# A change to a kernel

A Trainium2 kernel in raw Bass. Each change is traced through the code before it is run; then its result is given, and at the end why.

## The inputs

From the reference program:

~~~python
D_MODEL = 2048
BATCH = 1
SEQ = 256
DEPTH = 1
HEAD_DIM = 128
N_HEADS_DSA = 8
N_HEADS_MOBA = 8
KV_LATENT = 256
IDX_HEADS = 16
IDX_DIM = 64
DSA_TOPK_MAX = 256
MOBA_BLOCK = 256
MOBA_TOPK_MAX = 3
N_MEM = 256
N_HEADS_MEM = 4
D_FF = -(-8 * D_MODEL // (3 * 256)) * 256
ATTN_Q_BLOCK = 128
MOBA_Q_BLOCK = 64
DSA_WIDTH = N_HEADS_DSA * HEAD_DIM
MOBA_WIDTH = N_HEADS_MOBA * HEAD_DIM
MEM_WIDTH = N_HEADS_MEM * HEAD_DIM
SPLIT_SIZES = (DSA_WIDTH, KV_LATENT, IDX_HEADS * IDX_DIM, IDX_DIM, IDX_HEADS,
               MOBA_WIDTH, MOBA_WIDTH, MOBA_WIDTH, D_MODEL, D_MODEL)
IN_WIDTH = sum(SPLIT_SIZES)
ALPHA = (2.0 * DEPTH) ** 0.25
BETA = (8.0 * DEPTH) ** -0.25
LN_EPS = 1e-5
CHUNK = 64
Q_BLOCK = 128
N_HEADS = 4
BRANCH_W = N_HEADS * HEAD_DIM
N_BRANCH = 3
LEFT_CHUNKS = 8
BAND = (LEFT_CHUNKS + 1) * CHUNK
MAX_REL = 128
N_REL = 2 * MAX_REL + 1
QKVG_COLS = N_BRANCH * 4 * BRANCH_W
IN_COLS = QKVG_COLS + N_HEADS + N_BRANCH * D_MODEL
EPS = 1e-6
NEG = -1e30
def setup_inputs(seed=0):
    out = dict(first_inputs(seed))
    for name, value in second_inputs(seed + 1).items():
        if name != "x":
            out[name + "_2"] = value
    return out
def setup_inputs(seed=0):
    import zlib
    import numpy as np
    out = dict(_drawn_inputs(seed))
    spreads = {}
    factors = {'b_gate': 8.0,
     'kv_norm_g': 8.0,
     'idx_k_norm_g': 8.0,
     'idx_k_norm_b': 8.0,
     'norm_g_2': 7.067,
     'b_f_2': 64.0,
     'b_gate_2': 8.0,
     'qk_norm_g_2': 8.0}
    for name, (base, spread) in spreads.items():
        noise = np.random.default_rng([zlib.crc32(name.encode()), seed]).standard_normal(out[name].shape)
        drawn = base * np.exp(spread * noise) if base else spread * noise
        out[name] = __import__('jax').numpy.asarray(drawn.astype(out[name].dtype))
    for name, factor in factors.items():
        out[name] = (out[name] * factor).astype(out[name].dtype)
    return out
~~~

## The kernel

This version passes the check below. Parts that the changes do not touch are left out, as marked.

~~~python
from contextlib import ExitStack, contextmanager
import concourse.bass as bass
from concourse import mybir
F32 = mybir.dt.float32
F32R = mybir.dt.float32r
ACT = mybir.ActivationFunctionType
ALU = mybir.AluOpType
AX = mybir.AxisListType
ds = bass.ds
P = 128
S = 256
R = S // P
D = 2048
KT = D // P
HD = 128
NB = 512
# ... lines 17 to 20 left out
H_DSA, H_MOBA, H_MEM, H_B2 = 8, 8, 4, 4
# ... lines 22 to 33 left out
CW = P + S
TILE_COLS = ((0, P), (P, CW))
# ... lines 36 to 50 left out
G_FFN = (
    G_UV + H_DSA * HD // NB + 2 * 4 * (KT // GK + 8 // GK) + 4 * KT // GK
# ... lines 53 to 55 left out
N_GROUPS = (
    G_UV + H_DSA * HD // NB + 2 * 4 * (KT // GK + 8 // GK) + 4 * KT // GK
# ... lines 58 to 61 left out
FED_MEM = ({0: 0, 2: 1, 4: 2, 6: 3}, {0: 4, 2: 5, 4: 6, 6: 7})
FED_X = ({5: 0, 6: 1}, {j: j + 2 for j in range(6)})
FED_UP_2 = ({}, {}, {0: 0}, {0: 1}, {0: 2, 1: 3, 2: 4, 3: 5, 4: 6, 5: 7})
# ... lines 65 to 71 stand in the diff
        self.engine, self.per, self.local, self.loop_at = engine, per, {}, None
        self.base = {name: 1 for names in TOKENS.values() for name in names}
    def value(self, name, back=0):
        fixed = self.base.get(name, 0) + self.local.get(name, 0) - back
        if self.loop_at is None:
            return fixed
        i, key = self.loop_at
        step = self.per.get((key, name), 0)
        assert fixed > 0 or step == 0 or self.per.get("counting"), (key, name, fixed)
        return fixed + i * step if step else fixed
    def next(self, name, n=1):
        self.local[name] = self.local.get(name, 0) + n
        return self.value(name)
    def mark(self, mark, name):
        self.per[("mark", mark)] = self.value(name)
    def at(self, mark):
        return self.per.get(("mark", mark), 1)
    @contextmanager
    def loop(self, eng, name, n):
        for k, v in self.local.items():
            self.base[k] = self.base.get(k, 0) + v
        self.local = {}
        key = (self.engine, name)
        with eng.Fori(0, n) as i:
            self.loop_at = (i, key)
            yield i
        self.loop_at = None
        for k, v in self.local.items():
            if self.per.get("counting"):
                self.per[(key, k)] = v
            assert self.per[(key, k)] == v
            self.base[k] = self.base.get(k, 0) + n * v
        self.local = {}
# ... lines 105 to 111 left out
    return not isinstance(value, int) or value > 0
def two_blocks(nc, a, out, per):
    ctx = ExitStack()
# ... lines 115 to 120 stand in the diff
                sems[name] = ctx.enter_context(nc.semaphore("s_" + name))
            return sems[name]
        stage = sb("stage", [P, SLOTS, GK, NB])
# ... lines 124 to 129 left out
        ident = sb("ident", [P, P])
        ones = sb("ones", [P, P])
        causal = sb("causal", [P, CW])
# ... lines 133 to 142 stand in the diff
        qk_g = sb("qk_g", [P, 4])
        bf_v = sb("bf_v", [P, H_B2])
        logf = sb("logf", [P, R, H_B2])
        f_a = sb("f_a", [P, R, H_B2])
        f_b = sb("f_b", [P, R, H_B2])
        c_q = sb("c_q", [P, R, H_B2])
# ... lines 149 to 158 left out
        rsum = sb("rsum", [P, R])
        rinv = sb("rinv", [P, R])
        shift = sb("shift", [P, 8])
# ... lines 162 to 170 stand in the diff
            ("relu_s", [P, CW], F32),
            ("score", [P, CW], F32),
            ("lat_nat", [P, R, LAT], F32),
# ... lines 174 to 176 left out
            ("bias_d", [P, CW], F32),
            ("bias_m", [P, CW], F32),
# ... lines 179 to 183 left out
        (kd_t,) = shared(("kd_t", [P, H_DSA, S], F32))
        bias4 = sb("bias4", [P, H_B2, CW], F32)
        silu_g = sb("silu_g", [P, R, NB], F32)
        upto = sb("upto", [P, R, S], F32)
        wf = sb("wf", [P, KT, H_B2], F32)
# ... lines 189 to 194 stand in the diff
            ("qi_t", [P, IDX_H // 2, S], F32), ("qd_t", [P, H_DSA, S], F32),
            ("oh", [P, H_DSA, S], F32R), ("ol", [P, H_DSA, S], F32R), ("gate_a", [P, R, D], F32))
        (_, _, v_dsa) = shared(
            ("pad1", [P, 2 * H_MOBA, S], F32), ("pad2", [P, R, H_MOBA * HD], F32),
            ("v_dsa", [P, R, H_DSA * HD], F32))
        (_, uk_nat, wk_hi, wk_lo) = shared(
            ("pad_uk", [P, 6 * 8 * S], F32), ("uk_nat", [P, H_DSA, LAT], F32),
            ("wk_hi", [P, 2, H_DSA * HD], F32R), ("wk_lo", [P, 2, H_DSA * HD], F32R))
        (_, gate_b) = shared(("pad", [P, 3 * 8 * S], F32), ("gate_b", [P, R, D], F32))
        x_res = sb("x_res", [P, R, D])
        (mem_nat, mem_hl, kmem_t, vmem) = shared(
            ("mem_nat", [P, R, D], F32), ("mem_hl", [P, KT, 2, S], F32R),
            ("kmem_t", [P, H_MEM, S], F32), ("vmem", [P, R, H_MEM * HD], F32))
# ... lines 208 to 210 left out
        (_, more_stage, more_hi, more_lo) = shared(
            ("pad_more", [P, 32 * S], F32), ("more_stage", [P, MORE, GK, NB], F32),
            ("more_hi", [P, MORE, GK, NB], F32R), ("more_lo", [P, MORE, GK, NB], F32R))
        (q2_t, k2_t, v2, s2_t, y_h, y_l, gate2, merged2) = shared(
            ("q2_t", [P, H_B2, S], F32), ("k2_t", [P, H_B2, S], F32), ("v2", [P, R, BR_W], F32),
            ("s2_t", [P, H_B2, S], F32), ("y_h", [P, H_B2, S], F32R), ("y_l", [P, H_B2, S], F32R),
            ("gate2", [P, R, D], F32), ("merged2", [P, R, D], F32))
# ... lines 218 to 221 left out
        ps = ctx.enter_context(nc.psum_tensor("b_ps", [P, 8, NB], F32))
        ACC, TP, SC, AUX, PT, OT = 0, 2, 4, 5, 6, 7
# ... lines 224 to 237 left out
        def flat(x):
            return x.rearrange("p a n -> p (a n)")
# ... lines 240 to 250 left out
        def _(sp):
# ... lines 252 to 300 left out
            for j in range(KT // GK):
                group(a["w_out"], j * GK * P, NB)
                if j == 1:
                    sp.wait_ge(sem("tp_free"), c.at("fed"))
# ... lines 305 to 333 left out
            for b in range(3):
                sp.wait_ge(sem("tile_out1"), c.at(f"final{b}"))
                sp.dma_start(out[:, b * NB:(b + 1) * NB].rearrange("(r p) n -> p r n", p=P),
                             x_res[:, :, b * NB:(b + 1) * NB]).then_inc(sem("out"), 16)
            for r in range(R):
                sp.wait_ge(sem(f"tile_out{r}"), c.at(f"last{r}"))
# ... lines 340 to 342 left out
        def _(pool):
# ... lines 344 to 348 left out
            pool.memset(ident[:, :], 0.0).then_inc(sem("pool_step"), 1)
            pool.wait_ge(sem("pool_step"), c.next("pool_step"))
# ... lines 351 to 355 left out
            pool.memset(ones[:, :], 1.0).then_inc(sem("pool_step"), 1)
            pool.wait_ge(sem("pool_step"), c.next("pool_step"))
            pool.memset(causal[:, :], 0.0).then_inc(sem("pool_step"), 1)
            pool.wait_ge(sem("pool_step"), c.next("pool_step"))
            pool.memset(strict_t[:, :], 0.0).then_inc(sem("pool_step"), 1)
            pool.wait_ge(sem("pool_step"), c.next("pool_step"))
            pool.memset(lower[:, :], 1.0).then_inc(sem("pool_step"), 1)
            pool.wait_ge(sem("pool_step"), c.next("pool_step"))
            pool.iota(bias_m[:, 0:P], pattern=[[1, P]], base=0, channel_multiplier=-1,
                      allow_small_or_imprecise_dtypes=True).then_inc(sem("pool_step"), 1)
            pool.wait_ge(sem("pool_step"), c.next("pool_step"))
            pool.iota(bias_m[:, P:CW], pattern=[[1, S]], base=-P, channel_multiplier=-1,
                      allow_small_or_imprecise_dtypes=True).then_inc(sem("pool_step"), 1)
            pool.wait_ge(sem("pool_step"), c.next("pool_step"))
            for t, (lo, hi) in enumerate(TILE_COLS):
                pool.affine_select(out=causal[:, lo:hi], in_=causal[:, lo:hi], compare_op=ALU.is_ge,
                                   fill=NEG, base=t * P, pattern=[[-1, hi - lo]], channel_multiplier=1)\
                    .then_inc(sem("pool_step"), 1)
                pool.wait_ge(sem("pool_step"), c.next("pool_step"))
                pool.affine_select(out=bias_m[:, lo:hi], in_=bias_m[:, lo:hi], compare_op=ALU.is_ge,
                                   fill=NEG, base=t * P, pattern=[[-1, hi - lo]], channel_multiplier=1)\
                    .then_inc(sem("pool_step"), 1)
                pool.wait_ge(sem("pool_step"), c.next("pool_step"))
            for t, (lo, hi) in enumerate(((0, S), (S, CW))):
                pool.affine_select(out=strict_t[:, lo:hi], in_=strict_t[:, lo:hi], compare_op=ALU.is_gt,
                                   fill=NEG, base=0, pattern=[[1, hi - lo]], channel_multiplier=-1)\
                    .then_inc(sem("pool_step"), 1)
                pool.wait_ge(sem("pool_step"), c.next("pool_step"))
            pool.affine_select(out=lower[:, :], in_=lower[:, :], compare_op=ALU.is_ge, fill=0.0,
                               base=0, pattern=[[-1, P]], channel_multiplier=1).then_inc(sem("pool_step"), 1)
            pool.wait_ge(sem("pool_step"), c.next("pool_step"))
# ... lines 387 to 391 left out
            for edge, at in ((row[:, 0:side], side), (row[:, side + 2 * MAX_REL + 1:], side + 2 * MAX_REL)):
                pool.tensor_copy(edge, row[:, at:at + 1].to_broadcast([H_B2, side])).then_inc(sem("pool_step"), 1)
                pool.wait_ge(sem("pool_step"), c.next("pool_step"))
            load(ext, row, "ext")
            pool.wait_ge(sem("heads_out"), c.at("q_idx"))
# ... lines 397 to 399 left out
            load(uk_nat[:, :, :], a["w_uk"].rearrange("(h p) c -> p h c", p=HD), "uk")
            with c.loop(pool, "qk_m", 3) as i:
                pool.wait_ge(sem("idx_done"), c.next("idx_done", 4))
                pool.tensor_copy(qi_st[:, :, :], qi_t[:, ds(i * 2 + 2, 2), :]).then_inc(sem("qi_staged"), 1)
            def stage_heads(name, n, q_src, v_src):
                with c.loop(pool, name, n) as i:
                    pool.wait_ge(sem("s_done"), i + c.at(name + "s"))
# ... lines 407 to 412 stand in the diff
                    for r in range(R):
                        pool.wait_ge(sem(f"tile_out{r}"), i + tiles + 1)
                        ins = pool.tensor_tensor(merged[:, r, cols], merged[:, r, cols], gate[:, r, cols], ALU.add)
                    ins.then_inc(sem("summed"), 1)
                    c.next("summed")
# ... lines 418 to 425 stand in the diff
            c.mark("summed1", "summed")
            pool.wait_ge(sem("tile_out1"), c.at("merged"))
            load(vec_a[:, :], rows(a["ln_g"][0, :]), "vec")
            load(vec_b[:, :], rows(a["ln_b"][0, :]), "vec")
            pool.wait_ge(sem("tp_free"), c.at("fed"))
# ... lines 431 to 441 left out
            pool.memset(upto[:, :, :], 1.0).then_inc(sem("pool_step"), 1)
            pool.wait_ge(sem("pool_step"), c.next("pool_step"))
            for t in range(R):
                pool.affine_select(out=upto[:, t, :], in_=upto[:, t, :], compare_op=ALU.is_ge, fill=0.0,
                                   base=-t * P, pattern=[[1, S]], channel_multiplier=-1).then_inc(sem("pool_step"), 1)
                pool.wait_ge(sem("pool_step"), c.next("pool_step"))
# ... lines 448 to 450 left out
            def centre_scale(n, r):
                x = x_res[:, r, n * NB:(n + 1) * NB]
                pool.tensor_scalar(x, x, mv[:, r, 0:1], rstd[:, r:r + 1], ALU.subtract, ALU.mult)\
                    .then_inc(sem("pool_step"), 1)
                c.next("pool_step")
            def weigh(n, r):
                cols = slice(n * NB, (n + 1) * NB)
                x = x_res[:, r, cols]
                pool.tensor_tensor(x, x, vec_a[:, cols], ALU.mult).then_inc(sem("pool_step"), 1)
                pool.wait_ge(sem("pool_step"), c.next("pool_step"))
                return pool.tensor_tensor(x, x, vec_b[:, cols], ALU.add)
            for m in range(3):
                if m == 0:
                    pool.wait_ge(sem("norm_ready"), 1)
                    for n in (2, 3):
                        for r in range(R):
                            centre_scale(n, r)
                        for r in range(R):
                            pool.wait_ge(sem("pool_step"), c.value("pool_step"))
# ... lines 470 to 472 left out
                else:
                    if m == 1:
                        for g in range(G_FFN, G_FFN + 2):
                            slot, _ = slot_of(g)
                            pool.wait_ge(sem("hi"), g + 1)
# ... lines 478 to 490 left out
                    pool.wait_ge(sem("pool_step"), third)
# ... lines 492 to 495 left out
                    pool.wait_ge(sem("tp_done"), c.at(f"turned{m}"))
                    if m == 1:
                        pool.wait_ge(sem("tile_out1"), c.at("first_hidden"))
# ... lines 499 to 505 left out
                elif m == 1:
                    for n in range(4):
                        dst, src = ((vec_a, a["ln_g"]), (vec_b, a["ln_b"]))[n // 2]
                        cols = slice(n % 2 * D // 2, (n % 2 + 1) * D // 2)
                        pool.wait_ge(sem("tile_out1"), c.at("first_hidden") + 2 * n + 1)
                        load(dst[:, cols], rows(src[2, cols]), "vec")
            load(vec_a[:, :], rows(a["b_gate_2"][0, 0:D]), "vec")
            pool.wait_ge(sem("ext"), 32)
# ... lines 514 to 520 stand in the diff
                if n == 0:
                    pool.wait_ge(sem("s_read"), c.at("forget"))
                    pool.wait_ge(sem("tile_out1"), c.at("ups0") + 4)
                    for h in range(H_B2):
                        for lo, hi in TILE_COLS:
# ... lines 526 to 529 left out
                else:
                    merge(f"merge{n}", merged2, gate2, c.at(f"ups{n}"))
                    c.mark(f"summed_b{n}", "summed")
        @block.tensor
        def _(pe):
            c = Counts("pe", per)
            mm, T = nc.tensor.matmul, nc.tensor.transpose
            def group(kt, first, last, hi, lo, n=NB):
                slot, _ = slot_of(c.base.get("g", 0) + c.local.get("g", 0))
# ... lines 539 to 577 left out
            def heads_block(banks, hl, hook=None, before=None):
                others = c.value("heads_out")
                for j in range(KT // GK):
                    if before:
                        before(j)
                    slot, _ = slot_of(c.value("g"))
# ... lines 584 to 586 left out
                        pe.wait_ge(sem("hi"), 1)
# ... lines 588 to 659 left out
            def feed_normed(m, hook=None):
# ... lines 661 to 684 left out
                for j in range(2, KT // GK):
# ... lines 686 to 690 left out
                        feed_batch(x_res, j + 2)
                    if hook:
# ... lines 693 to 721 stand in the diff
            pe.wait_ge(sem("ident"), 1)
            def x_landed(t):
# ... lines 724 to 784 left out
            def keys_dsa(b):
                others = c.value("heads_out")
                for n, bank in enumerate(KEYS_DSA):
# ... lines 788 to 792 left out
                    for ct in range(2):
                        ins = mm(ps[:, bank, 0:S], wk_lo[:, ct, cols], lat_hi[:, ct, :], start=False, stop=ct == 1)
# ... lines 795 to 802 left out
            for b in range(H_DSA * HD // NB):
                keys_dsa(b)
                weights(kts=GK, hi=lat_hi, lo=lat_lo)
            pe.wait_ge(sem("heads_out"), c.value("heads_out"))
# ... lines 807 to 820 stand in the diff
            with c.loop(pe, "dsa", 4) as i:
                weights(hook=two_heads(i, kd_t))
            def last_head_at(group_):
                def before(j):
                    if j == group_:
                        pe.wait_ge(sem("o_free"), c.value("o_free"))
                return before
            with c.loop(pe, "up_a", 4):
                weights(kts=8, hi=oh, lo=ol, before=last_head_at(3))
            km_t = qkm_t[:, H_MOBA:, :]
            with c.loop(pe, "moba", 4) as i:
# ... lines 832 to 835 left out
            def merged_by(mark, n):
                pe.wait_ge(sem("summed"), max(1, c.at(mark) - D // NB + n + 1))
# ... lines 838 to 878 left out
            def mem_scores(h):
# ... lines 880 to 882 left out
                ins.then_inc(sem("s_done"), 1)
                c.next("s_read")
            def mem_turn(h):
# ... lines 886 to 890 left out
                ins.then_inc(sem("t_done"), 1)
            def mem_heads(j):
                if j == 2:
                    pe.wait_ge(sem("tp_free"), c.value("tp_free"))
                    pe.wait_ge(sem("heads_out"), c.value("heads_out"))
                    pe.wait_ge(sem("s_read"), c.value("s_read"))
                    pe.wait_ge(sem("o_free"), c.value("o_free"))
# ... lines 898 to 905 left out
                elif j == 6:
                    pe.wait_ge(sem("s_read"), c.value("s_read"))
# ... lines 908 to 910 left out
            for kt in range(2):
                pe.wait_ge(sem(f"tile_out{kt}"), c.value(f"tile_out{kt}"))
                for h in range(H_MEM):
                    if kt == 0:
                        pe.wait_ge(sem("pt_ready"), c.next("pt_ready"))
                    ins = mm(mem_out[h], vmem[:, kt, h * HD:(h + 1) * HD],
                             mem_pt[h][:, kt * S:(kt + 1) * S], start=kt == 0, stop=kt == 1)
                    if kt == 1:
                        ins.then_inc(sem("o_done"), 1)
                        c.next("o_free")
            for b in range(4):
                def merged_heads(j):
                    if b == 0:
                        pe.wait_ge(sem("o_free"), c.value("o_free", 2 - 2 * j))
# ... lines 925 to 956 left out
            for n in range(3):
# ... lines 958 to 994 left out
                pe.wait_ge(sem("tp_free"), c.value("tp_free"))
                with c.loop(pe, f"branch{n}", 4) as i:
# ... lines 997 to 1007 stand in the diff
                            pe.wait_ge(sem("s_read"), c.value("s_read"))
                            for t, (lo, hi) in enumerate(((0, S), (S, CW))):
                                ins = mm(ps[:, SC, lo:hi], q_st[:, t * P:(t + 1) * P],
                                         q2_t[:, ds(i, 1), t * P:S], start=True, stop=True)
                            ins.then_inc(sem("s_done"), 1)
                            c.next("s_read")
                        if j == 3:
                            pe.wait_ge(sem("p_ready"), c.next("p_ready"))
                            mm(ps[:, PT, 0:S], lower[:, :], aux_b[:, 0:S], start=True, stop=False)
                            mm(ps[:, PT, P:S], ones[:, :], aux_b[:, S:CW], start=False, stop=True)
                            mm(ps[:, PT, S:CW], lower[:, :], aux_b[:, S:CW], start=True, stop=True)\
# ... lines 1019 to 1025 stand in the diff
                        for b in range(2):
                            weights(kts=4, hi=y_h, lo=y_l, before=last_head_at(1))
                else:
# ... lines 1029 to 1035 left out
        def _(act):
# ... lines 1037 to 1049 left out
                   .then_inc(sem("hi"), 1)
# ... lines 1051 to 1074 left out
            def heads_rest(banks, dst, grouped=True):
                for n, bank in enumerate(banks):
# ... lines 1077 to 1080 left out
                    act.activation(dst[:, n, :], ps[:, bank, S:2 * S], ACT.Copy).then_inc(sem("heads_rest"), 1)
            def heads_of(b):
                dst, at = (qi_t, b) if b < 2 else (qd_t, b - 2) if b < 4 else (qkm_t, b - 4)
# ... lines 1084 to 1112 left out
            def feed_normed(m, scale=None, hook=None):
# ... lines 1114 to 1131 left out
                for t in (2, 3):
                    act.wait_ge(sem("tp_done"), c.next("tp_done"))
                    for k, at in enumerate(columns(t)):
                        act.activation(nat[:, t - 2, k * S:(k + 1) * S], ps[:, bank_of(t, True), k * S:(k + 1) * S],
                                       ACT.Identity, bias=ln_bc[:, m - 1, at], scale=ln_gc[:, m - 1, at])                            .then_inc(sem("act_step"), 1)
                        c.next("act_step")
                    act.wait_ge(sem("act_step"), c.value("act_step"))
                    act.activation(x_hi[:, 2 * t:2 * t + 2, :], nat[:, t - 2, :].rearrange("p (k s) -> p k s", k=2),
                                   ACT.Copy).then_inc(sem("hi_t"), 1)
# ... lines 1141 to 1155 left out
            def exps():
                act.wait_ge(sem("nmax"), c.next("nmax"))
                c.next("s_read")
                for t, (lo, hi) in enumerate(TILE_COLS):
                    ins = act.activation(logits[:, 0, lo:hi], logits[:, 0, lo:hi], ACT.Exp,
                                         bias=nmax[:, t:t + 1], accum_out=rsum[:, t:t + 1])
                ins.then_inc(sem("exp_done"), 1)
# ... lines 1163 to 1169 stand in the diff
            src = a["w_in"][0:GK * P, C_QIDX:C_QIDX + NB].rearrange("(t p) n -> p t n", p=P)
            act.dma_start(stage[:, 0, :, :], src).then_inc(sem("landed0"), 16)
            for name in TOKENS["act"]:
# ... lines 1173 to 1179 left out
            for _ in range(AHEAD):
# ... lines 1181 to 1194 left out
            for b in range(4):
                def index_pair(j):
                    if j in (0, 4):
                        for dst, bank in ((relu_s[:, :], AUX), (aux_b[:, 0:CW], OT)):
                            act.wait_ge(sem("idx_done"), c.next("idx_done"))
                            if c.value("relu_used", 1) > 0:
                                act.wait_ge(sem("relu_used"), c.value("relu_used", 1))
                            act.activation(dst, ps[:, bank, 0:CW], ACT.Relu).then_inc(sem("idx_read"), 1)
# ... lines 1203 to 1205 left out
            for b in range(2):
                def latent_hi(j):
                    if b == 0 and j == 0:
                        act.activation(lat_hi, lat_t[:, :, :], ACT.Copy).then_inc(sem("lat_hi"), 1)
# ... lines 1210 to 1220 left out
            c.mark("v_dsa", "tile_out1")
# ... lines 1222 to 1283 left out
            def mem_exps(h):
# ... lines 1285 to 1289 left out
                ins.then_inc(sem("s_read"), 1)
                c.next("s_read")
            def mem_probs(h):
                act.wait_ge(sem("t_done"), c.next("t_done"))
                act.activation(mem_pt[h], ps[:, MEM_PT[h], :], ACT.Copy).then_inc(sem("pt_ready"), 1)
            def mem_upper(h):
                act.wait_ge(sem("o_done"), c.next("o_done"))
                act.activation(om_h[:, h, :], mem_out[h], ACT.Copy).then_inc(sem("oh_done"), 1)
            def mem_heads(j):
                if j == 2:
                    act.wait_ge(sem("t_done"), c.value("t_done"))
# ... lines 1301 to 1345 left out
            act.activation(wf2[:, :, 0:H_B2], wf[:, :, :], ACT.Copy).then_inc(sem("wf_hi"), 1)
            def squares(j):
# ... lines 1348 to 1354 left out
                if n == 0:
                    act.wait_ge(sem("t_done"), c.value("t_done"))
# ... lines 1357 to 1368 left out
            for n in range(3):
# ... lines 1370 to 1394 left out
                with c.loop(act, f"branch{n}", 4) as i:
# ... lines 1396 to 1400 left out
                    def stick(j):
                        if j == 0:
                            log1p_exp(aux_b[:, 0:CW], logits[:, 1, 0:CW], "s_read")
                        if j == 3:
                            c.next("t_done")
                            act.wait_ge(sem("nmax"), c.next("nmax"))
                            act.wait_ge(sem("o_done"), c.value("o_done"))
                            act.activation(probs_t[:, 0:CW], logits[:, 0, 0:CW], ACT.Exp)\
                               .then_inc(sem("pt_ready"), 1)
# ... lines 1410 to 1439 left out
        def _(dve):
            c = Counts("dve", per)
            def split():
# ... lines 1443 to 1445 left out
                slot, _ = slot_of(c.base.get("lo_done", 0) + c.local.get("lo_done", 0))
                dve.wait_ge(sem("hi"), c.next("hi"))
                n = width(g)
                dve.tensor_tensor(rest(slot)[:, :, 0:n], landing(slot)[:, :, 0:n],
                                  upper(slot)[:, :, 0:n].bitcast(F32), ALU.subtract).then_inc(sem("lo_done"), 1)
# ... lines 1451 to 1521 left out
            def logits_in(bias, op=ALU.add):
                dve.wait_ge(sem("s_done"), c.next("s_done"))
                dve.wait_ge(sem("t_done"), c.value("t_done"))
                dve.scalar_tensor_tensor(out=logits[:, 0, 0:CW], in0=ps[:, SC, 0:CW], scalar=SCALE,
                                         in1=bias, op0=ALU.mult, op1=op).then_inc(sem("s_read"), 1)
                dve.wait_ge(sem("s_read"), c.next("s_read"))
                for t, (lo, hi) in enumerate(TILE_COLS):
# ... lines 1529 to 1532 left out
            def normalise(tiles, x, ready=("exp_done",)):
# ... lines 1534 to 1536 left out
                for t, (lo, hi) in enumerate(tiles):
                    ins = dve.tensor_scalar(x[:, lo:hi], x[:, lo:hi], rinv[:, t:t + 1], None, ALU.mult)
                ins.then_inc(sem("p_ready"), 1)
# ... lines 1540 to 1545 stand in the diff
                dve.tensor_tensor(lo, ps[:, OT, 0:S], hi.bitcast(F32), ALU.subtract).then_inc(sem("o_free"), 1)
            def gates_in(gate, vec, i, by=None):
                for r in range(R):
                    tile_done(r)
                    out_, bias = gate[:, r, ds(i * NB, NB)], vec[:, ds(i * NB, NB)]
# ... lines 1551 to 1577 left out
            def statistics(i, r):
                cols = ds(i * NB, NB)
                dve.wait_ge(sem(f"tile_out{r}"), c.value(f"tile_out{r}"))
                dve.bn_stats(flat(stats[:, r, ds(i, 1), :]), x_res[:, r, cols]).then_inc(sem("dve_step"), 1)
                dve.wait_ge(sem("dve_step"), c.next("dve_step"))
            def centre(cols, rows=range(R)):
                for r in rows:
                    x = x_res[:, r, cols]
                    dve.scalar_tensor_tensor(out=x, in0=x, scalar=mv[:, r, 0:1], in1=vec_a[:, cols],
                                             op0=ALU.subtract, op1=ALU.mult).then_inc(sem("dve_step"), 1)
# ... lines 1588 to 1595 left out
            def rows_normed(r, vecs):
                dve.bn_aggr(mv[:, r, :], flat(stats[:, r, :, :])).then_inc(sem("dve_step"), 1)
# ... lines 1598 to 1651 left out
            def norm_root(vecs):
                for r in range(R):
                    dve.bn_aggr(mv[:, r, :], flat(stats[:, r, :, :])).then_inc(sem("dve_step"), 1)
# ... lines 1655 to 1676 left out
            def heads_of(b):
                dst, at = (qi_t, b) if b < 2 else (qd_t, b - 2) if b < 4 else (qkm_t, b - 4)
# ... lines 1679 to 1710 left out
            def keys_normed():
# ... lines 1712 to 1714 left out
                for r in range(R):
                    x = kidx2[:, r, 0:IDX_D]
                    dve.scalar_tensor_tensor(out=x, in0=x, scalar=mv[:, r, 0:1], in1=ik_g[:, :],
                                             op0=ALU.subtract, op1=ALU.mult).then_inc(sem("dve_step"), 1)
# ... lines 1719 to 1740 left out
            def index_pair(b, j):
                if j not in (0, 4):
                    return
                for n, relu in enumerate((relu_s, aux_b)):
# ... lines 1745 to 1751 left out
                    ins.then_inc(sem("relu_used"), 1)
                    dve.wait_ge(sem("relu_used"), c.next("relu_used"))
# ... lines 1754 to 1801 left out
            for b in range(H_DSA * HD // NB):
                heads_out(KEYS_DSA, kd_t[:, 4 * b:4 * b + 4, :])
# ... lines 1804 to 1807 left out
            def two_heads(i, bias, gate, vec):
                def hook(j):
                    if j in (0, 3):
                        if j == 3:
                            out_lo(flat(oh[:, ds(i * 2, 1), :]), flat(ol[:, ds(i * 2, 1), :]))
                        dve.tensor_scalar(bias, bias, 0.5, None, ALU.mult).then_inc(sem("dve_step"), 1)
# ... lines 1814 to 1820 stand in the diff
                        gates_in(gate, vec, i)
                return hook
            c.mark("dsas", "s_done")
            c.per[("mark", "dsao")] = 1
            with c.loop(dve, "dsa", 4) as i:
                weights(hook=two_heads(i, bias_d[:, :], gate_a, vec_a))
            with c.loop(dve, "up_a", 4) as i:
                weights(kts=8)
                gated(gate_a, gate_a, i, False)
            c.mark("mobas", "s_done")
            c.per[("mark", "mobao")] = 1 + H_DSA
            with c.loop(dve, "moba", 4) as i:
# ... lines 1833 to 1873 left out
            def mem_maxima(h):
                dve.wait_ge(sem("s_done"), c.next("s_done"))
# ... lines 1876 to 1880 left out
            def mem_norm(h):
                dve.wait_ge(sem("s_read"), c.next("s_read"))
# ... lines 1883 to 1889 left out
            def mem_rest(h):
                dve.wait_ge(sem("oh_done"), c.next("oh_done"))
                c.next("o_done")
                dve.tensor_tensor(om_l[:, h, :], mem_out[h], om_h[:, h, :].bitcast(F32), ALU.subtract)\
                   .then_inc(sem("o_free"), 1)
# ... lines 1895 to 1970 left out
            for n in range(3):
# ... lines 1972 to 1984 left out
                def k_hook(j):
# ... lines 1986 to 1989 left out
                    if n == 0 and j == 2:
                        dve.wait_ge(sem("f_done"), c.next("f_done"))
                        dve.tensor_copy(f_t[:, :], ps[0:2 * H_B2, AUX, 0:S]).then_inc(sem("f_nat"), 1)
                    if n == 0 and j == 5:
# ... lines 1994 to 2002 left out
                        dve.scalar_tensor_tensor(out=logf[:, :, :], in0=f_a[:, :, :], scalar=0.0, in1=f_b[:, :, :],
                                                 op0=ALU.min, op1=ALU.subtract).then_inc(sem("logf_ready"), 1)
# ... lines 2005 to 2013 left out
                def v_hook(j):
# ... lines 2015 to 2038 left out
                    if n == 1 and j >= 4:
                        h = j - 4
                        if h == 0:
                            dve.wait_ge(sem("rel"), 16 * 8)
                            dve.wait_ge(sem("t_done"), c.value("t_done"))
# ... lines 2044 to 2047 left out
                        dve.tensor_copy(bias4[:, h, :], logits[:, 0, 0:CW]).then_inc(sem("dve_step"), 1)
# ... lines 2049 to 2057 left out
                c.mark(f"branch{n}s", "s_done")
                c.per[("mark", f"branch{n}o")] = 1 + c.value("oh_done")
                dve.wait_ge(sem("vec"), 176 + 16 * n)
                if n == 2:
                    dve.wait_ge(sem("summed"), c.at("summed_b1"))
                with c.loop(dve, f"branch{n}", 4) as i:
                    def soft(j):
# ... lines 2065 to 2071 stand in the diff
                            dve.wait_ge(sem("t_done"), c.value("t_done"))
                            dve.tensor_scalar(logits[:, 1, 0:CW], ps[:, SC, 0:CW], SCALE, None, ALU.mult)\
                                .then_inc(sem("s_read"), 1)
                            dve.wait_ge(sem("s_read"), c.next("s_read"))
                            dve.wait_ge(sem("ln_done"), c.next("ln_done"))
                            dve.scalar_tensor_tensor(out=aux_b[:, 0:CW], in0=logits[:, 1, 0:CW], scalar=0.0,
                                                     in1=aux_b[:, 0:CW], op0=ALU.max, op1=ALU.add)\
                                .then_inc(sem("dve_step"), 1)
                            dve.wait_ge(sem("dve_step"), c.next("dve_step"))
                            dve.tensor_tensor(aux_b[:, 0:CW], aux_b[:, 0:CW], strict_t[:, :], ALU.add)\
# ... lines 2082 to 2089 left out
                        if j == 3:
                            dve.wait_ge(sem("t_done"), c.next("t_done"))
                            dve.tensor_tensor(logits[:, 0, 0:CW], logits[:, 1, 0:CW], ps[:, PT, 0:CW],
                                              ALU.subtract).then_inc(sem("nmax"), 1)
                            c.next("pt_ready")
                    def both(j):
                        (soft if n < 2 else stick)(j)
                        if j == 5:
                            dve.wait_ge(sem("o_done"), c.next("o_done"))
# ... lines 2099 to 2102 left out
                            dve.tensor_tensor(flat(y_l[:, ds(i, 1), :]), aux_a[:, 0:S],
                                              flat(y_h[:, ds(i, 1), :]).bitcast(F32), ALU.subtract)\
                               .then_inc(sem("o_free"), 1)
# ... lines 2106 to 2129 left out
_INS = {
# ... lines 2131 to 2147 left out
def kernel(**inputs):
# ... lines 2149 to 2151 left out
    shapes = {k: s for k, (_, s) in _INS.items()}
# ... lines 2153 to 2160 left out
~~~

## The check

Each version is built for the chip and then run in the instruction-level simulator with its race detector on. The run must end, and the outputs must be finite and agree with the reference within bounds. A version can fail by a data race, a semaphore race, a deadlock, NaN or inf, wrong values, a read of memory that it has not written, or a refusal by the build. The simulator fills memory that was never written with NaN and refuses most reads of bytes that still belong to an earlier tile.

## Change 1, to the kernel above

~~~diff
--- before.py
+++ after.py
@@ -65,7 +65,7 @@
 TOKENS = {
     "pe": ("s_done", "t_done", "o_done"),
     "act": ("pt_ready", "idx_read"),
-    "dve": ("s_read", "o_free", "relu_used"),
+    "dve": ("s_read", "o_free", "relu_used", "pt_rest"),
 }
 class Counts:
     def __init__(self, engine, per):
@@ -115,6 +115,9 @@
     with ctx:
         def sb(name, shape, dt=F32):
             return ctx.enter_context(nc.sbuf_tensor("b_" + name, shape, dt))
+        def shared(*shapes):
+            with ExitStack() as own:
+                return [own.enter_context(nc.sbuf_tensor("b_" + n, s, t)) for n, s, t in shapes]
         sems = {}
         def sem(name):
             if name not in sems:
@@ -133,10 +136,13 @@
         strict_t = sb("strict_t", [P, CW])
         lower = sb("lower", [P, P])
         nat = sb("nat", [P, R, NB])
+        _, pt_lo = shared(("pad_logits", [P, NB], F32), ("pt_lo", [P, S], F32R))
         logits = sb("logits", [P, 2, NB])
+        (pt_hi,) = shared(("pt_hi", [P, S], F32R))
         probs_t = sb("probs_t", [P, NB])
         aux_a = sb("aux_a", [P, NB])
         aux_b = sb("aux_b", [P, NB])
+        _, q_hi, v_hi = shared(("pad_q", [P, P], F32), ("q_hi", [P, P], F32R), ("v_hi", [P, HD], F32R))
         q_st = sb("q_st", [P, S])
         v_st = sb("v_st", [P, R, HD])
         best8 = sb("best8", [P, 8])
@@ -162,9 +168,6 @@
         ln_gc = sb("ln_gc", [P, 2, 4])
         ln_bc = sb("ln_bc", [P, 2, 4])
         sb("align", [P, 112 - 3 * 8])
-        def shared(*shapes):
-            with ExitStack() as own:
-                return [own.enter_context(nc.sbuf_tensor("b_" + n, s, t)) for n, s, t in shapes]
         (qi_st, relu_s, score, lat_nat, lat_t, kidx2, kidx_t, bias_d, bias_m, w_idx, kv_g,
          ik_g, ik_b) = shared(
             ("qi_st", [P, 2, S], F32),
@@ -189,6 +192,9 @@
         wf2 = sb("wf2", [P, KT, 2 * H_B2], F32R)
         f_t = sb("f_t", [2 * H_B2, S], F32)
         g_col = sb("g_col", [P, KT], F32)
+        _, k_hi, k_lo, q_lo, v_lo = shared(
+            ("pad_idx", [P, 128], F32), ("k_hi", [P, S], F32R), ("k_lo", [P, S], F32R),
+            ("q_lo", [P, P], F32R), ("v_lo", [P, HD], F32R))
         sb("pad_small", [P, 1024])
         (qkm_t, vm, qi_t, qd_t, oh, ol, gate_a) = shared(
             ("qkm_t", [P, 2 * H_MOBA, S], F32), ("vm", [P, R, H_MOBA * HD], F32),
@@ -407,6 +413,24 @@
                     pool.tensor_copy(q_st[:, :], flat(q_src[:, ds(i, 1), :])).then_inc(sem("q_staged"), 1)
                     pool.wait_ge(sem("o_done"), i + c.at(name + "o"))
                     pool.tensor_copy(v_st[:, :, :], v_src[:, :, ds(i * HD, HD)]).then_inc(sem("v_staged"), 1)
+            def stage_soft(name, n, q_src, k_src, v_src):
+                with c.loop(pool, name, n) as i:
+                    pool.wait_ge(sem("s_done"), i + c.at(name + "s"))
+                    q1, k = flat(q_src[:, ds(i, 1), P:S]), flat(k_src[:, ds(i, 1), :])
+                    pool.tensor_copy(q_hi[:, :], q1)
+                    pool.tensor_copy(k_hi[:, :], k).then_inc(sem("pool_step"), 1)
+                    pool.wait_ge(sem("pool_step"), c.next("pool_step"))
+                    pool.tensor_copy(q_st[:, 0:P], flat(q_src[:, ds(i, 1), 0:P]))
+                    pool.tensor_tensor(q_lo[:, :], q1, q_hi[:, :].bitcast(F32), ALU.subtract)
+                    pool.tensor_tensor(k_lo[:, :], k, k_hi[:, :].bitcast(F32), ALU.subtract)\
+                        .then_inc(sem("q_staged"), 1)
+                    pool.wait_ge(sem("o_done"), i + c.at(name + "o"))
+                    v0 = v_src[:, 0, ds(i * HD, HD)]
+                    pool.tensor_copy(v_hi[:, :], v0).then_inc(sem("pool_step"), 1)
+                    pool.wait_ge(sem("pool_step"), c.next("pool_step"))
+                    pool.tensor_copy(v_st[:, 1, :], v_src[:, 1, ds(i * HD, HD)])
+                    pool.tensor_tensor(v_lo[:, :], v0, v_hi[:, :].bitcast(F32), ALU.subtract)\
+                        .then_inc(sem("v_staged"), 1)
             def merge(name, merged, gate, tiles):
                 with c.loop(pool, name, D // NB) as i:
                     cols = ds(i * NB, NB)
@@ -418,8 +442,8 @@
             pool.wait_ge(sem("tile_out0"), c.at("v_dsa"))
             pool.wait_ge(sem("tile_out1"), c.at("v_dsa"))
             pool.wait_ge(sem("heads_out"), c.at("k_dsa"))
-            stage_heads("dsa", H_DSA, qd_t, v_dsa)
-            stage_heads("moba", H_MOBA, qkm_t[:, 0:H_MOBA, :], vm)
+            stage_soft("dsa", H_DSA, qd_t, kd_t, v_dsa)
+            stage_soft("moba", H_MOBA, qkm_t[:, 0:H_MOBA, :], qkm_t[:, H_MOBA:, :], vm)
             pool.wait_ge(sem("s_done"), H_MOBA + c.at("mobas"))
             load(x_res[:, :, :], a["x"].rearrange("(r p) n -> p r n", p=P), "x_res")
             merge("merge_b", gate_a, gate_b, c.at("ups_b"))
@@ -514,7 +538,10 @@
             for n in range(3):
                 pool.wait_ge(sem("tp_free"), c.at(f"q2_{n}"))
                 pool.wait_ge(sem("tile_out1"), c.at(f"v2_{n}"))
-                stage_heads(f"branch{n}", H_B2, q2_t if n < 2 else k2_t, v2)
+                if n < 2:
+                    stage_soft(f"branch{n}", H_B2, q2_t, k2_t, v2)
+                else:
+                    stage_heads(f"branch{n}", H_B2, k2_t, v2)
                 if n < 2:
                     pool.wait_ge(sem("tile_out1"), c.at(f"gates2_{n}"))
                     load(vec_a[:, :], rows(a["b_gate_2"][0, (n + 1) * D:(n + 2) * D]), "vec")
@@ -693,29 +720,35 @@
                         hook(j)
                 for r in range(R):
                     c.next(f"tile_out{r}")
-            def scores(pairs):
+            def scores(keys):
                 pe.wait_ge(sem("s_read"), c.value("s_read"))
-                for t, (lo, hi) in enumerate(TILE_COLS):
-                    for k, (q, keys) in enumerate(pairs):
-                        ins = mm(ps[:, SC, lo:hi], q[:, t * P:(t + 1) * P], keys(hi - lo),
-                                 start=k == 0, stop=k == len(pairs) - 1)
-                ins.then_inc(sem("s_done"), 1)
+                mm(ps[:, SC, 0:P], q_st[:, 0:P], keys, start=True, stop=True)
+                mm(ps[:, SC, P:CW], q_hi[:, :], k_hi[:, :], start=True, stop=False)
+                mm(ps[:, SC, P:CW], q_lo[:, :], k_hi[:, :], start=False, stop=False)
+                mm(ps[:, SC, P:CW], q_hi[:, :], k_lo[:, :], start=False, stop=True).then_inc(sem("s_done"), 1)
                 c.next("s_read")
             def turn_probs():
                 pe.wait_ge(sem("p_ready"), c.next("p_ready"))
                 pe.wait_ge(sem("pt_ready"), c.value("pt_ready"))
+                pe.wait_ge(sem("pt_rest"), c.value("pt_rest"))
                 for j in range(3):
                     ins = T(ps[:, PT, j * P:(j + 1) * P], logits[:, 0, j * P:(j + 1) * P], ident[:, :])
                 ins.then_inc(sem("t_done"), 1)
                 c.next("pt_ready")
-            def weigh(bank, col, v0, v1):
-                mm(ps[:, bank, col:col + S], v0, probs_t[:, 0:S], start=True, stop=False)
-                return mm(ps[:, bank, col + P:col + S], v1, probs_t[:, S:CW], start=False, stop=True)
-            def outputs():
+                c.next("pt_rest")
+            def outputs(split_v):
                 pe.wait_ge(sem("pt_ready"), c.value("pt_ready"))
+                if split_v:
+                    pe.wait_ge(sem("pt_rest"), c.value("pt_rest"))
                 pe.wait_ge(sem("o_free"), c.value("o_free"))
                 pe.wait_ge(sem("v_staged"), c.next("v_staged"))
-                weigh(OT, 0, v_st[:, 0, :], v_st[:, 1, :]).then_inc(sem("o_done"), 1)
+                if split_v:
+                    mm(ps[:, OT, 0:S], v_hi[:, :], pt_hi[:, :], start=True, stop=False)
+                    mm(ps[:, OT, 0:S], v_lo[:, :], pt_hi[:, :], start=False, stop=False)
+                    mm(ps[:, OT, 0:S], v_hi[:, :], pt_lo[:, :], start=False, stop=False)
+                else:
+                    mm(ps[:, OT, 0:S], v_st[:, 0, :], probs_t[:, 0:S], start=True, stop=False)
+                mm(ps[:, OT, P:S], v_st[:, 1, :], probs_t[:, S:CW], start=False, stop=True).then_inc(sem("o_done"), 1)
                 c.next("o_free")
             for name in TOKENS["pe"]:
                 pe.nop().then_inc(sem(name), 1)
@@ -807,14 +840,14 @@
             def two_heads(i, keys):
                 def head_scores(h):
                     pe.wait_ge(sem("q_staged"), c.next("q_staged"))
-                    scores([(q_st, lambda n: keys[:, ds(h, 1), 0:n])])
+                    scores(keys[:, ds(h, 1), 0:P])
                 def hook(j):
                     if j == 0:
                         head_scores(i * 2)
                     if j in (2, 5):
                         turn_probs()
                     if j in (3, 6):
-                        outputs()
+                        outputs(True)
                     if j == 3:
                         head_scores(i * 2 + 1)
                 return hook
@@ -997,11 +1030,11 @@
                     def soft(j):
                         if j == 0:
                             pe.wait_ge(sem("q_staged"), c.next("q_staged"))
-                            scores([(q_st, lambda m: k2_t[:, ds(i, 1), 0:m])])
+                            scores(k2_t[:, ds(i, 1), 0:P])
                         if j == 3:
                             turn_probs()
                         if j == 5:
-                            outputs()
+                            outputs(True)
                     def stick(j):
                         if j == 0:
                             pe.wait_ge(sem("q_staged"), c.next("q_staged"))
@@ -1019,7 +1052,7 @@
                                 .then_inc(sem("t_done"), 1)
                             c.next("pt_ready")
                         if j == 5:
-                            outputs()
+                            outputs(False)
                     weights(hook=soft if n < 2 else stick)
                 if n < 2:
                     with c.loop(pe, f"up2_{n}", 2):
@@ -1163,7 +1196,8 @@
             def probs_out(used):
                 act.wait_ge(sem("t_done"), c.next("t_done"))
                 act.wait_ge(sem(used), c.value(used))
-                act.activation(probs_t[:, 0:CW], ps[:, PT, 0:CW], ACT.Copy).then_inc(sem("pt_ready"), 1)
+                act.activation(probs_t[:, S:CW], ps[:, PT, S:CW], ACT.Copy).then_inc(sem("pt_ready"), 1)
+                act.activation(pt_hi[:, :], ps[:, PT, 0:S], ACT.Copy).then_inc(sem("pt_hi"), 1)
             def out_hi(dst):
                 act.wait_ge(sem("o_done"), c.next("o_done"))
                 act.activation(dst, ps[:, OT, 0:S], ACT.Copy).then_inc(sem("oh_done"), 1)
@@ -1540,6 +1574,11 @@
             def softmax(bias, op=ALU.add):
                 logits_in(bias, op)
                 normalise(TILE_COLS, logits[:, 0, :])
+            def probs_rest():
+                c.next("t_done")
+                dve.wait_ge(sem("pt_hi"), c.next("pt_hi"))
+                dve.tensor_tensor(pt_lo[:, :], ps[:, PT, 0:S], pt_hi[:, :].bitcast(F32), ALU.subtract)\
+                    .then_inc(sem("pt_rest"), 1)
             def out_lo(hi, lo):
                 dve.wait_ge(sem("oh_done"), c.next("oh_done"))
                 c.next("o_done")
@@ -1814,7 +1853,7 @@
                         dve.wait_ge(sem("dve_step"), c.next("dve_step"))
                         softmax(bias)
                     if j in (2, 5):
-                        c.next("t_done")
+                        probs_rest()
                     if j == 6:
                         out_lo(flat(oh[:, ds(i * 2 + 1, 1), :]), flat(ol[:, ds(i * 2 + 1, 1), :]))
                     if j == 7:
@@ -2065,7 +2104,7 @@
                         if j == 0:
                             softmax(flat(bias4[:, ds(i, 1), :]), ALU.subtract if n == 0 else ALU.add)
                         if j == 3:
-                            c.next("t_done")
+                            probs_rest()
                     def stick(j):
                         if j == 0:
                             dve.wait_ge(sem("s_done"), c.next("s_done"))
~~~

### Trace

1. Hunks in order.
- `TOKENS["dve"]` gains `pt_rest`.
- `shared` is defined earlier.
- New F32R views are `pt_lo`, `pt_hi`, `q_hi`, `v_hi`, and a group `k_hi`, `k_lo`, `q_lo`, `v_lo` placed just before `pad_small`.
- Pool gains `stage_soft` for dsa, moba and branches 0 and 1. Branch 2 keeps `stage_heads`.
- PE `scores`, `turn_probs` and `outputs` become hi/lo products on banks SC, PT and OT.
- ACT `probs_out` writes `probs_t[:, S:CW]` and `pt_hi`.
- DVE gains `probs_rest`, called where a bare `c.next("t_done")` stood.

2. Where do the new views lie? `shared` releases its tensors, so the next `sb` reuses the bytes.
- `pad_logits` is 2048 B per partition and `pt_lo` takes bytes 2048 to 3072. `logits` covers 4096 B, so `pt_lo` is `logits[:, 1, 0:256]`.
- `pt_hi` (1024 B) is `probs_t[:, 0:256]`.
- `pad_q` is 512 B, `q_hi` takes 512 to 1024 and `v_hi` 1024 to 1536. With `q_st` and `v_st` at 1024 B each, `q_hi` is `q_st[:, P:S]` and `v_hi` is `v_st[:, 0, :]`.
- The halves still used as F32, `q_st[:, 0:P]`, `v_st[:, 1, :]` and `probs_t[:, S:CW]`, are disjoint from these. Each group is smaller than what follows it, so the total does not grow.

3. Does the K group cover a live tensor? It takes 512 + 1024 + 1024 + 512 + 512 = 3584 B inside the 4096 B of `pad_small`. That space also overlays the end of the group starting at `qi_st`. From that shared start, `bias4` 6144, `silu_g` 4096, `upto` 2048, `wf` 256, `wf2` 512, `f_t` 1024 and `g_col` 64 put `pad_idx` at 14144 and `k_hi` at 14656. The shapes of `kidx2` and `kidx_t` are left out, so the end of `bias_m` cannot be summed from printed lines. `pad_idx` does skip 512 B before `k_hi`. The gains at the tail (`kv_g`, `ik_g`, `ik_b`) belong to the latent and index-key norms, which precede dsa. No printed line shows an overlap with a live bias.

4. Pool, trip 0 of dsa. It waits `s_done` at `dsas`, copies `q_hi`, copies `k_hi` with `pool_step`, waits, then writes `q_st[:, 0:P]`, `q_lo` and `k_lo`, the last raising `q_staged`. Does one increment cover the uncounted `q_hi` copy? The Trainium skill says a Pool core begins the next instruction only after its own share, and completion is joined over all eight cores. The wait on `k_hi` therefore covers `q_hi` on every core, and likewise `q_st` and `q_lo` are covered by `k_lo`.

5. Loop counts: `c.next("pool_step")` occurs twice a trip, so eight trips advance the base by 16. `Counts.loop` records 2 in the counting pass and asserts it later. Trip i waits base + 2i + 1 and base + 2i + 2. Only Pool raises it in printed lines.

6. Are the sources written before Pool reads K? For dsa, Pool waits `heads_out` at `k_dsa`; the marking line is left out. Moba keys are `qkm_t[:, H_MOBA:, :]`, produced by `heads_of` ahead of the DSA keys. For branches 0 and 1 the waits are `tp_free` at `q2_{n}` and `tile_out1` at `v2_{n}`; branch 2 staged from `k2_t` behind the same named pair. The K tensor cannot be replaced before its scores, because PE waits `q_staged` before raising `s_done`.

7. WAR on staging. Trip 1 waits for `s_done` one higher, so PE has finished with `q_hi`, `q_lo`, `k_hi` and `k_lo`. `v_hi`, `v_lo` and `v_st[:, 1, :]` wait `o_done`, raised by the last OT matmul; PE matmuls complete in program order by the skill.

8. Scores in SC. Columns 0:128 are one closed F32 product. Columns 128:384 are hi·hi with `start=True`, then lo·hi and hi·lo accumulated. The second start clears bits over the whole bank but no data, and nothing accumulates into 0:128 afterwards. Shapes are [128,128] stationary and [128,256] moving, the same regions `TILE_COLS` gave.

9. Outputs in OT. Three products cover 0:S, then `v_st[:, 1, :]` adds on P:S. `turn_probs` puts key tile 0 for both query tiles in PT 0:256 and key tile 1 in 256:384, matching `pt_hi`, `pt_lo` and `probs_t[:, S:CW]`. The dropped lo·lo term is second order, like the weights scheme.

10. PT bank. ACT reads S:CW (raising `pt_ready`), then 0:S (raising `pt_hi`). DVE waits `pt_hi` before reading PT, so the two do not collide. Could PE overwrite PT after the early `pt_ready`? `pe.wait_ge(sem("pt_rest"), c.value("pt_rest"))` in `turn_probs` answers: 1 for head 0 (the token), 2 for head 1, and so on. `outputs(True)` waits the incremented value, so later users of bank 6 also follow DVE's read. The nop loop for the DVE token is left out; the PE loop over `TOKENS` and the head of the ACT one are printed.

11. WAR on `pt_lo` and `pt_hi`: ACT waits the next `t_done`, and PE issued the previous outputs before that turn (j=3 before j=5, j=6 before the next j=2). DVE then waits `pt_hi`, so the chain holds for both. In branch 2, DVE writes `logits[:, 1]` after `s_done`, which follows branch 1's outputs. ACT's Exp into `probs_t[:, 0:CW]` waits `o_done`.

12. Can the new DVE wait close a cycle? At j=2 DVE needs ACT's copy, which needs PE's turn at j=2, which needs `p_ready` from DVE's j=0. PE's j=3 outputs then need `pt_rest` from DVE's j=2, already passed. DVE at j=3 already blocked in `out_lo` on PE's j=3 outputs, so blocking on a same-numbered PE hook has a precedent within this loop. j=5 and 6 repeat it; branches use 3 and 5. ACT's hook placement is left out, but its copy must precede `out_hi`, which `out_lo` awaits at j=3, before the second softmax. No cycle follows.

13. Legality. Pool touches only SBUF. The DVE subtraction has one PSUM input and writes SBUF. F32R meets F32R in each new matmul, and `v_st` with `probs_t` is F32 with F32. `c.next("t_done")` survives inside `probs_rest`, so later counts are unchanged.

14. Weighing: no fault follows from printed lines. The riskiest new access is DVE's late PT read, closed by the `pt_rest` wait in `turn_probs`. The leftover risks are the hidden sizes ahead of `k_hi` and the hidden `k_dsa` mark. The forecast is a pass.

Verdict before the run: it passes the check (chance of passing: 82 in 100).

### Result

The version passed the check. It also gave the right result on a Trainium2 chip.

## Why change 1 passed

A near version failed with a data race:

~~~text
PsumBankConflict: PSUM bank conflict (core 0): DVE READ(b_ps) and the earlier Activation READ(b_ps) both use PSUM bank 6, partitions 0-31, and nothing orders them: the earlier instruction is Activation instruction #181 and engine DVE is only synchronized with Activation instructions through #180.
Prior Instruction I-11577 : ACT Activation out=[dt.float32@b_probs_t_set+256:[[512, 128], [1, 128]]] in=[dt.float32@b_ps_set+3328:[[4096, 128], [1, 128]], 0, 1, 0] func=ActivationFunctionType.Copy  update:S[s_pt_ready]++1
[cut]
~~~

From that version to this one:

~~~diff
--- before.py
+++ after.py
@@ -420,6 +420,6 @@
                     pool.tensor_copy(q_hi[:, :], q1)
                     pool.tensor_copy(k_hi[:, :], k).then_inc(sem("pool_step"), 1)
+                    pool.wait_ge(sem("pool_step"), c.next("pool_step"))
                     pool.tensor_copy(q_st[:, 0:P], flat(q_src[:, ds(i, 1), 0:P]))
-                    pool.wait_ge(sem("pool_step"), c.next("pool_step"))
                     pool.tensor_tensor(q_lo[:, :], q1, q_hi[:, :].bitcast(F32), ALU.subtract)
                     pool.tensor_tensor(k_lo[:, :], k, k_hi[:, :].bitcast(F32), ALU.subtract)\
@@ -428,6 +428,6 @@
                     v0 = v_src[:, 0, ds(i * HD, HD)]
                     pool.tensor_copy(v_hi[:, :], v0).then_inc(sem("pool_step"), 1)
+                    pool.wait_ge(sem("pool_step"), c.next("pool_step"))
                     pool.tensor_copy(v_st[:, 1, :], v_src[:, 1, ds(i * HD, HD)])
-                    pool.wait_ge(sem("pool_step"), c.next("pool_step"))
                     pool.tensor_tensor(v_lo[:, :], v0, v_hi[:, :].bitcast(F32), ALU.subtract)\
                         .then_inc(sem("v_staged"), 1)
@@ -1197,6 +1197,6 @@
                 act.wait_ge(sem("t_done"), c.next("t_done"))
                 act.wait_ge(sem(used), c.value(used))
+                act.activation(probs_t[:, S:CW], ps[:, PT, S:CW], ACT.Copy).then_inc(sem("pt_ready"), 1)
                 act.activation(pt_hi[:, :], ps[:, PT, 0:S], ACT.Copy).then_inc(sem("pt_hi"), 1)
-                act.activation(probs_t[:, S:CW], ps[:, PT, S:CW], ACT.Copy).then_inc(sem("pt_ready"), 1)
             def out_hi(dst):
                 act.wait_ge(sem("o_done"), c.next("o_done"))
~~~

The easiest place to break is bank 6. `probs_out` now reads `ps[:, PT, ...]` twice on ACT, and `probs_rest` adds a DVE read of the same bank, partitions 0-127.

DVE's only wait there is `dve.wait_ge(sem("pt_hi"), c.next("pt_hi"))`. In the passing version the copy that raises `pt_hi` is ACT's second read. The Trainium skill gives ScalarE as strict FIFO, so this one wait covers both reads.

The near version issued the `pt_hi` copy first and the `probs_t[:, S:CW]` copy second. Its message names that second copy: output `b_probs_t_set+256`, input `b_ps_set+3328`, which is 6 × 512 + 256, and `s_pt_ready`. DVE was synchronized only through #180, so #181 was unordered against its read.

The columns are disjoint (0:256 against 256:384) and both accesses are reads. The rule that decides is in the message and in the skill's PSUM page: two engines on one bank and quadrant collide, reads against reads included. Per the skill that raises an error on trn2 and mostly gives readers wrong data; no chip run of the near version is shown.

PE's later overwrite of bank 6 is held by `pe.wait_ge(sem("pt_rest"), c.value("pt_rest"))` in `turn_probs`.

The trace in hindsight. The forecast was right. Step 10 decided it: "ACT reads S:CW (raising `pt_ready`), then 0:S (raising `pt_hi`)", so DVE's wait follows both reads; the near version's message confirms that this order matters.

One sentence of step 1 is false, without bearing on the forecast: `turn_probs` does not become a hi/lo product. It keeps its three transposes into PT and gains only the `pt_rest` wait and count; `scores` and `outputs` are the ones split. 

Step 3 (the bytes ahead of `k_hi`), step 6 (the `k_dsa` mark and the writes before the branch waits), step 10 (the DVE token's nop) and step 12 (ACT's hook placement) rest partly on left-out lines. The simulator pass settles these doubts for the checker, and the right result on the chip agrees for that run.

To carry over. When one engine reads a PSUM bank several times and a second engine newly reads that bank on a shared quadrant, check that the semaphore it waits on covers the last of those reads, even where columns are disjoint and nothing is written.
